# A change to a kernel

A Trainium2 kernel in Tile for eight cores. Each change is traced through the code before it is run; then its result is given, and at the end why.

## The inputs

From the reference program:

~~~python
D_MODEL = 1024
BATCH = 1
SEQ = 1024
DEPTH = 1
DEC_BATCH = 1
DEC_SEQ = 256
PAST_LEN = 128
D_CONV = D_MODEL
CONV_WIDTH = 3
D_MLSTM = D_MODEL
N_MLSTM_HEADS = 4
HEAD_DIM = D_MLSTM // N_MLSTM_HEADS
CHUNK = 128
N_GATE_SLOTS = 4
D_IN = 4 * D_CONV + 5 * D_MLSTM + N_GATE_SLOTS * N_MLSTM_HEADS + 2 * D_MODEL
EPS = 1e-6
NEG_BIG = -1e30
kernel_name = "hybrid_conv_mlstm_bidir_encoder"
_drawn_inputs = setup_float32
def setup_float32(seed: int = 0) -> dict:
    key = jax.random.key(0)
    ks = jax.random.split(key, 20)
    f32 = jnp.float32
    D = D_MODEL
    nrm = lambda k, shape, s: jax.random.normal(k, shape, f32) * s
    forget_base = 3.0 + jnp.linspace(0.0, 3.0, N_MLSTM_HEADS, dtype=f32)
    b_gates = jnp.stack([
        nrm(ks[0], (DEPTH, N_MLSTM_HEADS), 0.1),
        forget_base + nrm(ks[1], (DEPTH, N_MLSTM_HEADS), 0.1),
        nrm(ks[2], (DEPTH, N_MLSTM_HEADS), 0.1),
        forget_base + nrm(ks[3], (DEPTH, N_MLSTM_HEADS), 0.1),
    ], axis=1)
    return {
        "x_prompt": nrm(ks[4], (BATCH, SEQ, D), 1.0),
        "x_sample": nrm(ks[5], (DEC_BATCH, DEC_SEQ, D), 1.0),
        "c_prompt": nrm(ks[6], (BATCH, D), 1.0),
        "c_sample": nrm(ks[7], (DEC_BATCH, D), 1.0),
        "w_ada": nrm(ks[8], (DEPTH, D, 3 * D), 0.1 * D ** -0.5),
        "b_ada": nrm(ks[9], (DEPTH, 3 * D), 0.02),
        "norm_g": 1.0 + nrm(ks[10], (DEPTH, D), 0.02),
        "w_in": nrm(ks[11], (DEPTH, D, D_IN), D ** -0.5),
        "b_gates": b_gates,
        "conv_w": nrm(ks[12], (DEPTH, CONV_WIDTH, D_CONV), CONV_WIDTH ** -0.5),
        "conv_b": nrm(ks[13], (DEPTH, D_CONV), 0.02),
        "mh_norm_g": 1.0 + nrm(ks[14], (DEPTH, D_MLSTM), 0.02),
        "w_proj_conv": nrm(ks[15], (DEPTH, D_CONV, D), D_CONV ** -0.5),
        "w_proj_mlstm": nrm(ks[16], (DEPTH, D_MLSTM, D), D_MLSTM ** -0.5),
        "w_out": nrm(ks[17], (DEPTH, D, D), D ** -0.5),
        "final_norm_g": 1.0 + nrm(ks[18], (D,), 0.02),
    }
def setup_float32(seed=0):
    import zlib
    import numpy as np
    out = dict(_drawn_inputs(seed))
    spreads = {}
    factors = {'b_ada': 6.929,
     'norm_g': 8.0,
     'b_gates': 4.101,
     'conv_b': 172.109,
     'mh_norm_g': 200.0,
     'w_proj_mlstm': 3.117,
     'final_norm_g': 22.149}
    for name, (base, spread) in spreads.items():
        noise = np.random.default_rng([zlib.crc32(name.encode()), seed]).standard_normal(out[name].shape)
        drawn = base * np.exp(spread * noise) if base else spread * noise
        out[name] = jnp.asarray(drawn.astype(out[name].dtype))
    for name, factor in factors.items():
        out[name] = (out[name] * factor).astype(out[name].dtype)
    return out
def setup_inputs():
    return {k: jnp.asarray(v).astype(jnp.bfloat16) for k, v in setup_float32(0).items()}
~~~

## The kernel

This version passes the check below.

~~~python
import numpy as np
import concourse.bass as bass
import concourse.tile as tile
from concourse import mybir
BF = mybir.dt.bfloat16
F16 = mybir.dt.float16
F32 = mybir.dt.float32
ALU = mybir.AluOpType
ACT = mybir.ActivationFunctionType
AX = mybir.AxisListType
EPS = 1e-6
NEG = -1.0e30
NCH = 12
G8 = [list(range(8))]
ALLAX = ("core_a", "core_b", "hbm")
def input_shard_spec():
    return {
        "w_ada": (None, None, ALLAX),
        "b_ada": (None, ALLAX),
    }
def _tables():
    ident = np.eye(128, dtype=np.float32)
    s = np.arange(128)[:, None]
    t = np.arange(128)[None, :]
    mf = np.where(s <= t, 0.0, NEG).astype(np.float32)
    mb = np.where(s >= t, 0.0, NEG).astype(np.float32)
    const = np.concatenate([ident, mf, mb], axis=1)
    sel = np.zeros((2, 256), np.float32)
    sel[0, :128] = 1.0
    sel[1, 128:] = 1.0
    core = np.zeros((8, 128, 4), np.float32)
    for p in range(8):
        core[p, :, 0] = p % 2
        core[p, :, 1] = 1 - p % 2
        core[p, :, 2] = 16.0 * (p % 2)
        core[p, :, 3] = 16.0 * (1 - p % 2)
    return const, ident.astype(np.float16), sel, core
def kernel(tc, ins, outs):
    nc = tc.nc
    const_np, identh_np, sel_np, core_np = _tables()
    const_d = nc.inline_tensor(const_np, name="const_tab")
    identh_d = nc.inline_tensor(identh_np, name="identh_tab")
    sel_d = nc.inline_tensor(sel_np, name="sel_tab")
    core_d = nc.inline_tensor(core_np, name="core_tab")
    V, S, PE, GP, SP = nc.vector, nc.scalar, nc.tensor, nc.gpsimd, nc.sync
    x_p, x_s = ins["x_prompt"], ins["x_sample"]
    w_in = ins["w_in"]
    COL = dict(cb=0, cc=1024, cx=2048, cz=3072, q=4096, k=5120, v=6144, o=7168, mz=8192)
    GPRE, GMERGE = 9216, 9232
    with (
        tc.sbuf_pool(name="sb", bufs=1) as sb,
        tc.sbuf_pool(name="wk", bufs=2) as wk,
        tc.psum_pool(name="ps", bufs=1) as ps,
    ):
        def pmm(shape, dt=F32, name="mm"):
            return ps.tile(shape, dt, tag="mm", bufs=6, name=name)
        def ptr(shape, dt=F32, name="tr"):
            return ps.tile(shape, dt, tag="tr", bufs=2, name=name)
        ET = mybir.EngineType
        order = tc.manual_schedule(engines={ET.PE, ET.DVE, ET.Activation, ET.SP, ET.Pool})
        order.__enter__()
        wada = sb.tile([128, 8, 384], BF, name="wada", tag="wadagm")
        cT = sb.tile([128, 2, 8], BF, name="cT")
        S.dma_start(out=cT[:, 0, :], in_=ins["c_prompt"][0, :].rearrange("(p j) -> p j", j=8))
        S.dma_start(out=cT[:, 1, :], in_=ins["c_sample"][0, :].rearrange("(p j) -> p j", j=8))
        badar = sb.tile([1, 384], BF, name="badar")
        SP.dma_start(out=badar[:], in_=ins["b_ada"][:, :])
        ng8 = sb.tile([8, 128], BF, name="ng8")
        SP.dma_start(out=ng8[:], in_=ins["norm_g"][0, :].rearrange("(i p) -> i p", p=128))
        SP.dma_start(out=wada[:], in_=ins["w_ada"][0].rearrange("(p j) c -> p j c", j=8))
        identh = sb.tile([128, 128], F16, name="identh")
        SP.dma_start(out=identh[:], in_=identh_d[:, :])
        def pvec(name, src, n, dt=BF):
            t_ = sb.tile([128, n], dt, name=name)
            GP.dma_start(out=t_[:], in_=src)
            return t_
        wg16 = sb.tile([128, 8, 16], BF, name="wg16")
        GP.dma_start(out=wg16[:], in_=w_in[0, :, GPRE:GPRE + 16].rearrange("(k p) c -> p k c", p=128))
        bg = sb.tile([128, 16], BF, name="bg")
        GP.dma_start(out=bg[:], in_=ins["b_gates"].rearrange("o a b -> o (a b)").to_broadcast([128, 16]))
        pid = nc.partition_id()
        hh = pid // 2
        rr = pid % 2
        xt = []
        for tb in range(5):
            t_ = sb.tile([128, 1024], BF, name=f"x{tb}", tag=f"x{tb}")
            src = x_p[0, bass.ds(rr * 512 + tb * 128, 128), :] if tb < 4 else x_s[0, bass.ds(rr * 128, 128), :]
            S.dma_start(out=t_[:], in_=src)
            xt.append(t_)
        S.preload_act_table_set("natural_log_exp_and_others")
        ss = sb.tile([128, 6], F32, name="ss")
        V.memset(ss[:], 1024.0)
        epsc = sb.tile([128, 1], F32, name="epsc")
        V.memset(epsc[:], EPS)
        vt = sb.tile([128, 5, 257], BF, name="vt")
        V.memset(vt[:, :, 256:257], 1.0)
        onesr = sb.tile([2, 1], F32, name="onesr")
        V.memset(onesr[:], 1.0)
        onesb = sb.tile([128, 1], BF, name="onesb")
        V.memset(onesb[:], 1.0)
        onesr2 = sb.tile([1, 2], BF, name="onesr2")
        V.memset(onesr2[:], 1.0)
        identb = sb.tile([128, 128], BF, name="identb")
        V.tensor_copy(out=identb[:], in_=identh[:])
        ngb = sb.tile([128, 8], F32, name="ngb")
        hv = V.partition_id() // 2
        pmod = ptr([128, 3, 2], name="pmod")
        png = ptr([128, 8], name="png")
        PE.matmul(png[:], lhsT=ng8[:], rhs=identb[0:8, 0:8], start=True, stop=True)
        V.tensor_copy(out=ngb[:], in_=png[:])
        for i in range(3):
            for j in range(8):
                PE.matmul(pmod[:, i, :], lhsT=wada[:, j, i * 128:(i + 1) * 128], rhs=cT[:, :, j], start=(j == 0), stop=False)
            PE.matmul(pmod[:, i, :], lhsT=badar[:, i * 128:(i + 1) * 128], rhs=onesr2[:], start=False, stop=True)
        mymod = sb.tile([128, 6], F32, name="mymod")
        modi = V.tensor_copy(out=mymod[:].rearrange("p (i c) -> p i c", c=2), in_=pmod[:])
        allmod = sb.tile([128, 8, 6], F32, name="allmod")
        with tc.collective(replica_groups=G8, shared_outs=[allmod[:]], sems=1) as cc:
            cc.remote_dma_broadcast_einops(allmod[:], mymod[:], remote_sem=cc.sems[0], repeat="R p f -> S p R f")
            cc.wait_inc(cc.sems[0], 16, acquire=[allmod[:]])
        def gated(eng, out, in_):
            i_ = eng.dma_start(out=out, in_=in_)
            tc.add_manual_dep(i_.ins, modi.ins.name, mybir.DependencyInfo(mybir.DependencyClass.Sync, mybir.DependencyReason.DATA), reason="after the modulation send")
            return i_
        def wchunk(name):
            return sb.tile([128, 8, 260], BF, name=name, tag="wch", bufs=NCH)
        def wload(name, src, gate_=False):
            t_ = wchunk(name)
            (gated if gate_ else SP.dma_start)(*((SP,) if gate_ else ()), out=t_[:, :, 0:256], in_=src.rearrange("(k p) c -> p k c", p=128))
            return t_
        def wcols(name, off):
            return wload(name, w_in[0, :, bass.ds(hh * 256 + off, 256)], True)
        wvg = wchunk("wvg")
        gated(SP, wvg[:, :, 0:256], w_in[0, :, bass.ds(hh * 256 + COL["v"], 256)].rearrange("(k p) c -> p k c", p=128))
        wkk = wcols("wk", COL["k"])
        xh = sb.tile([2, 1024], BF, name="xh", tag="xhs")
        gated(SP, xh[0:1, :], x_p[0, bass.ds(512 - rr, 1), :])
        gated(SP, xh[1:2, :], x_s[0, bass.ds(128 - rr, 1), :])
        const = sb.tile([128, 384], F32, name="const")
        gated(SP, const[:], const_d[:, :])
        identf = const[:, 0:128]
        ident2 = identf[0:2, 0:2]
        wq = wcols("wq", COL["q"])
        sel = sb.tile([2, 256], F32, name="sel")
        gated(SP, sel[:], sel_d[:, :])
        u01 = sb.tile([128, 4], F32, name="u01")
        gated(SP, u01[:], core_d[bass.ds(pid, 1), :, :].rearrange("o p c -> (o p) c"))
        wmz = wcols("wmz", COL["mz"])
        wo = wcols("wo", COL["o"])
        wcc = wcols("wcc", COL["cc"])
        wcx = wcols("wcx", COL["cx"])
        wcb = wcols("wcb", COL["cb"])
        wcz = wcols("wcz", COL["cz"])
        cw = sb.tile([128, 2, 3], BF, name="cw")
        for i in range(3):
            gated(GP, cw[:, :, i], ins["conv_w"][0, i, bass.ds(hh * 256, 256)].rearrange("(b p) -> p b", p=128))
        cbias = sb.tile([128, 2], BF, name="cbias")
        gated(GP, cbias[:], ins["conv_b"][0, bass.ds(hh * 256, 256)].rearrange("(b p) -> p b", p=128))
        mhg = sb.tile([128, 2], BF, name="mhg")
        gated(GP, mhg[:], ins["mh_norm_g"][0, bass.ds(hh * 256, 256)].rearrange("(b p) -> p b", p=128))
        fgc = sb.tile([128, 8], BF, name="fgc")
        gated(GP, fgc[:], ins["final_norm_g"].rearrange("(i p) -> p i", p=128))
        xo_p = sb.tile([128, 1024], BF, name="xo_p")
        gated(SP, xo_p[:], x_p[0, bass.ds(rr * 512 + hh * 128, 128), :])
        xo_s = sb.tile([32, 1024], BF, name="xo_s")
        gated(SP, xo_s[:], x_s[0, bass.ds(rr * 128 + hh * 32, 32), :])
        wm = [wload(f"wm{i}", w_in[0, :, GMERGE + 256 * i:GMERGE + 256 * (i + 1)]) for i in range(8)]
        wpm = [wload(f"wpm{i}", ins["w_proj_mlstm"][0, :, 256 * i:256 * (i + 1)]) for i in range(4)]
        wpc = [wload(f"wpc{i}", ins["w_proj_conv"][0, :, 256 * i:256 * (i + 1)]) for i in range(4)]
        wou = [wload(f"wou{i}", ins["w_out"][0, :, 256 * i:256 * (i + 1)]) for i in range(4)]
        mhalf = sb.tile([128, 5], F32, name="mhalf")
        GP.memset(mhalf[:], -0.5)
        rstd = sb.tile([128, 6], F32, name="rstd")
        sqj = sb.tile([128, 1024], BF, name="sqj", tag="sqj")
        sqv = sb.tile([128, 1024], BF, name="sqv", tag="u")
        xn = [None] * 6
        hT = sb.tile([128, 8, 642], F16, name="hT")
        pts = [pmm([128, 4, 128], F16, name="pts") for _ in range(2)]
        ptp = [pmm([128, 2, 512], F16, name="ptp") for _ in range(4)]
        def sumsq(tb):
            np_ = 128 if tb < 5 else 2
            xx = xt[tb] if tb < 5 else xh
            if tb in (1, 3):
                V.scalar_tensor_tensor(out=sqv[0:np_, :], in0=xx[:], scalar=1.0, in1=xx[:], op0=ALU.mult, op1=ALU.mult, accum_out=ss[0:np_, tb:tb + 1])
            else:
                S.activation(out=sqj[0:np_, :], in_=xx[:], func=ACT.Square, accum_out=ss[0:np_, tb:tb + 1])
        def normed(g0, g1, dst):
            S.activation(out=rstd[:, g0:g1], in_=ss[:, g0:g1], func=ACT.Ln, scale=1.0 / 1024, bias=epsc[:, 0:1])
            S.activation(out=rstd[:, g0:g1], in_=rstd[:, g0:g1], func=ACT.Exp, scale=-0.5)
            for tb in range(g0, g1):
                np_ = 128 if tb < 5 else 2
                xx = xt[tb] if tb < 5 else xh
                xn[tb] = xx[:].bitcast(F16)
                V.tensor_scalar(out=xn[tb], in0=xx[:], scalar1=rstd[0:np_, tb:tb + 1], scalar2=None, op0=ALU.mult)
                for k in range(8):
                    PE.transpose(dst(tb, k), xn[tb][:, k * 128:(k + 1) * 128], identh[0:np_, 0:np_])
        for tb in range(5):
            sumsq(tb)
            if tb in (1, 3):
                normed(tb - 1, tb + 1, lambda tb_, k: ptp[k // 2][:, k % 2, tb_ * 128:(tb_ + 1) * 128])
        normed(4, 5, lambda tb_, k: pts[k // 4][:, k % 4, :])
        V.tensor_copy(out=wvg[:, :, 256:260], in_=wg16[:].rearrange("p k (s h) -> p k s h", h=4)[:, :, :, bass.ds(hv, 1)].rearrange("p k s o -> p k (s o)"))
        bg4 = sb.tile([128, 4], F32, name="bg4")
        V.tensor_copy(out=bg4[:], in_=bg[:].rearrange("p (s h) -> p s h", h=4)[:, :, bass.ds(hv, 1)].rearrange("p s o -> p (s o)"))
        modv = allmod[:].rearrange("p r (i c) -> p (r i) c", c=2)
        gs = sb.tile([128, 2, 8], F32, name="gs")
        for c in range(2):
            V.scalar_tensor_tensor(out=gs[:, c, :], in0=modv[:, 8:16, c], scalar=1.0, in1=ngb[:], op0=ALU.add, op1=ALU.mult)
        shp = modv[:, 0:8, :]
        def evict(c, k, a, b, src, on_v):
            if on_v:
                V.tensor_scalar(out=hT[:, k, a:b], in0=src, scalar1=gs[:, c, k:k + 1], scalar2=shp[:, k, c:c + 1], op0=ALU.mult, op1=ALU.add)
            else:
                S.activation(out=hT[:, k, a:b], in_=src, func=ACT.Identity, scale=gs[:, c, k:k + 1], bias=shp[:, k, c:c + 1])
        for k in range(8):
            evict(0, k, 0, 512, ptp[k // 2][:, k % 2, :], k < 5)
        for k in range(8):
            evict(1, k, 512, 640, pts[k // 4][:, k % 4, :], k // 4 == 0)
        gate = sb.tile([128, 2, 8], F32, name="gate")
        V.tensor_copy(out=gate[:].rearrange("p c k -> p k c"), in_=modv[:, 16:24, :])
        pth = ptr([128, 8, 2], F16, name="pth")
        sumsq(5)
        normed(5, 6, lambda tb_, k: pth[:, k, :])
        for c in range(2):
            hal = wk.tile([128, 8], F32, name="hal")
            V.tensor_tensor(out=hal[:], in0=pth[:, :, c], in1=gs[:, c, :], op=ALU.mult)
            V.tensor_tensor(out=hT[:, :, 640 + c], in0=hal[:], in1=shp[:, :, c], op=ALU.add)
        hown = sb.tile([128, 8, 160], F16, name="hown")
        gph = GP.partition_id() // 2
        GP.tensor_copy(out=hown[:, :, 0:128], in_=hT[:, :, bass.ds(gph * 128, 128)])
        GP.tensor_copy(out=hown[:, :, 128:160], in_=hT[:, :, bass.ds(gph * 32 + 512, 32)])
        cwf = sb.tile([128, 2, 3], F32, name="cwf")
        V.tensor_scalar(out=cwf[:], in0=cw[:], scalar1=0.5, scalar2=None, op0=ALU.mult)
        cbf = sb.tile([128, 2], F32, name="cbf")
        V.tensor_scalar(out=cbf[:], in0=cbias[:], scalar1=0.5, scalar2=None, op0=ALU.mult)
        mhf = sb.tile([128, 2], F32, name="mhf")
        V.tensor_scalar(out=mhf[:], in0=mhg[:], scalar1=0.25, scalar2=None, op0=ALU.mult)
        fgf = sb.tile([128, 8], F32, name="fgf")
        V.tensor_copy(out=fgf[:], in_=fgc[:])
        ghalf = sb.tile([128, 2, 8], F32, name="ghalf")
        V.tensor_scalar(out=ghalf[:], in0=gate[:], scalar1=0.5, scalar2=None, op0=ALU.mult)
        order.__exit__(None, None, None)
        order = tc.manual_schedule(engines={ET.PE})
        order.__enter__()
        gt = sb.tile([128, 5, 4], F32, name="gt")
        for tb in range(5):
            pv = pmm([128, 260], name="pv")
            for k in range(8):
                PE.matmul(pv[:], lhsT=hT[:, k, tb * 128:(tb + 1) * 128], rhs=wvg[:, k, :], start=(k == 0), stop=(k == 7))
            S.activation(out=vt[:, tb, 0:256], in_=pv[:, 0:256], func=ACT.Copy)
            V.tensor_tensor(out=gt[:, tb, :], in0=pv[:, 256:260], in1=bg4[:], op=ALU.add)
        lf2 = sb.tile([128, 5, 2], F32, name="lf2")
        i2 = sb.tile([128, 5, 2], F32, name="i2")
        g4 = gt[:].rearrange("p t (d s) -> p t d s", s=2)
        V.tensor_copy(out=i2[:], in_=g4[:, :, :, 0])
        nab = wk.tile([128, 5, 2], F32, name="nab")
        fpre = wk.tile([128, 5, 2], F32, name="fpre")
        V.tensor_copy(out=fpre[:], in_=g4[:, :, :, 1])
        V.scalar_tensor_tensor(out=nab[:], in0=fpre[:], scalar=-1.0, in1=fpre[:], op0=ALU.mult, op1=ALU.min)
        S.activation(out=nab[:], in_=nab[:], func=ACT.Exp)
        S.activation(out=nab[:], in_=nab[:], func=ACT.Ln, bias=1.0)
        V.scalar_tensor_tensor(out=lf2[:], in0=fpre[:], scalar=0.0, in1=nab[:], op0=ALU.min, op1=ALU.subtract)
        def proj_T(w_, blk, a, b, p_):
            for k in range(8):
                PE.matmul(p_[:, 0:b - a], lhsT=w_[:, k, blk * 128:(blk + 1) * 128], rhs=hT[:, k, a:b], start=(k == 0), stop=(k == 7))
        CH = ((0, 320), (320, 640))
        zm = sb.tile([128, 2, 640], BF, name="zm", tag="x4")
        def gates_block(blk):
            for a, b in CH:
                pz = pmm([128, 320], name="pz")
                proj_T(wmz, blk, a, b, pz)
                tz = wk.tile([128, 320], F32, name="tz", tag="tz")
                S.activation(out=tz[:], in_=pz[:], func=ACT.Tanh, scale=0.5)
                V.scalar_tensor_tensor(out=tz[:], in0=tz[:], scalar=1.0, in1=pz[:], op0=ALU.add, op1=ALU.mult)
                po = pmm([128, 320], name="po")
                proj_T(wo, blk, a, b, po)
                to = wk.tile([128, 320], F32, name="to", tag="yb")
                S.activation(out=to[:], in_=po[:], func=ACT.Tanh, scale=0.5)
                V.scalar_tensor_tensor(out=zm[:, blk, a:b], in0=to[:], scalar=1.0, in1=tz[:], op0=ALU.add, op1=ALU.mult)
        ytmp = sb.tile([128, 4, 2560], BF, name="ytmp", tag="big2")
        y8c, y8m = (ytmp[:, i, :].rearrange("p (s f) -> p s f", s=8) for i in range(2))
        yac, yam = (ytmp[:, 2 + i, :].rearrange("p (s f) -> p s f", s=8) for i in range(2))
        yc, ym = (v_.rearrange("p (h r) (b t) -> p h r b t", r=2, b=2)[:, :, 0] for v_ in (y8c, y8m))
        def conv_u(blk):
            u = sb.tile([128, 644], F32, name=f"u{blk}", tag="u")
            for a, b in ((0, 321), (321, 642)):
                pc = pmm([128, 321], name="pc")
                proj_T(wcc, blk, a, b, pc)
                ccs = wk.tile([128, 321], F32, name="ccs")
                S.activation(out=ccs[:], in_=pc[:], func=ACT.Copy)
                px = pmm([128, 321], name="px")
                proj_T(wcx, blk, a, b, px)
                if a == 0:
                    V.tensor_tensor(out=u[:, 1:322], in0=ccs[:], in1=px[:], op=ALU.mult)
                else:
                    V.tensor_tensor(out=u[:, 322:513], in0=ccs[:, 0:191], in1=px[:, 0:191], op=ALU.mult)
                    V.tensor_tensor(out=u[:, 515:643], in0=ccs[:, 191:319], in1=px[:, 191:319], op=ALU.mult)
                    hv2 = wk.tile([128, 2], F32, name="hv2")
                    V.tensor_tensor(out=hv2[:], in0=ccs[:, 319:321], in1=px[:, 319:321], op=ALU.mult)
                    V.tensor_scalar(out=u[:, 0:1], in0=hv2[:, 0:1], scalar1=u01[:, 0:1], scalar2=None, op0=ALU.mult)
                    V.tensor_scalar(out=u[:, 513:514], in0=hv2[:, 0:1], scalar1=u01[:, 1:2], scalar2=None, op0=ALU.mult)
                    V.tensor_scalar(out=u[:, 514:515], in0=hv2[:, 1:2], scalar1=u01[:, 0:1], scalar2=None, op0=ALU.mult)
                    V.tensor_scalar(out=u[:, 643:644], in0=hv2[:, 1:2], scalar1=u01[:, 1:2], scalar2=None, op0=ALU.mult)
            y = sb.tile([128, 642], F32, name=f"yconv{blk}")
            S.activation(out=y[:], in_=u[:, 0:642], func=ACT.Identity, scale=cwf[:, blk, 0:1], bias=cbf[:, blk:blk + 1])
            V.scalar_tensor_tensor(out=y[:], in0=u[:, 1:643], scalar=cwf[:, blk, 1:2], in1=y[:], op0=ALU.mult, op1=ALU.add)
            V.scalar_tensor_tensor(out=y[:], in0=u[:, 2:644], scalar=cwf[:, blk, 2:3], in1=y[:], op0=ALU.mult, op1=ALU.add)
            return y
        def conv_y(blk, y):
            for a, b, ya in ((0, 512, 0), (512, 640, 514)):
                n = b - a
                pb = pmm([128, 512], name="pb")
                proj_T(wcb, blk, a, b, pb)
                yb = wk.tile([128, 512], F32, name="yb", tag="yb")
                V.tensor_tensor(out=yb[:, 0:n], in0=y[:, ya:ya + n], in1=pb[:, 0:n], op=ALU.mult)
                pz = pmm([128, 512], name="pcz")
                proj_T(wcz, blk, a, b, pz)
                tz = wk.tile([128, 512], F32, name="tcz", tag="tz")
                S.activation(out=tz[:, 0:n], in_=pz[:, 0:n], func=ACT.Tanh, scale=0.5)
                V.scalar_tensor_tensor(out=tz[:, 0:n], in0=tz[:, 0:n], scalar=1.0, in1=pz[:, 0:n], op0=ALU.add, op1=ALU.mult)
                dst = yc[:, :, blk, 0:128] if a == 0 else yc[:, :, blk, 128:160]
                V.tensor_tensor(out=dst, in0=yb[:, 0:n].rearrange("p (h t) -> p h t", h=4), in1=tz[:, 0:n].rearrange("p (h t) -> p h t", h=4), op=ALU.mult)
        kT = sb.tile([128, 2, 640], F16, name="kT")
        qT = sb.tile([128, 2, 640], F16, name="qT")
        CH = ((0, 320), (320, 640))
        for blk in range(2):
            for a, b in CH:
                p_ = pmm([128, 320], name="pk")
                proj_T(wkk, blk, a, b, p_)
                S.activation(out=kT[:, blk, a:b], in_=p_[:], func=ACT.Copy, scale=1.0 / 16)
        LF = sb.tile([2, 640], F32, name="LF", tag="r0")
        II = sb.tile([2, 640], F32, name="II", tag="r1")
        for src, dst in ((lf2, LF), (i2, II)):
            pr = ptr([2, 512], name="prow")
            for tb in range(4):
                PE.transpose(pr[:, tb * 128:(tb + 1) * 128], src[:, tb, :], identf)
            V.tensor_copy(out=dst[:, 0:512], in_=pr[:])
            pr2 = ptr([2, 128], name="prow2")
            PE.transpose(pr2[:], src[:, 4, :], identf)
            V.tensor_copy(out=dst[:, 512:640], in_=pr2[:])
        Bd = [sb.tile([2, 640], F32, name=f"Bd{d}", tag=f"r{2+d}") for d in range(2)]
        Md = [sb.tile([2, 640], F32, name=f"Md{d}") for d in range(2)]
        Ad = [LF, II]
        SEQ = ((0, 512), (512, 640))
        def dsl(t_, a, b, d):
            v_ = t_[:, a:b]
            return v_ if d == 0 else v_[:, ::-1]
        for d in range(2):
            for a, b in SEQ:
                V.tensor_tensor_scan(out=dsl(Bd[d], a, b, d), data0=onesr[:].to_broadcast([2, b - a]), data1=dsl(LF, a, b, d), initial=0.0, op0=ALU.mult, op1=ALU.add)
                V.tensor_tensor_scan(out=dsl(Md[d], a, b, d), data0=dsl(LF, a, b, d), data1=dsl(II, a, b, d), initial=NEG, op0=ALU.add, op1=ALU.max)
        for d in range(2):
            V.tensor_tensor(out=Ad[d][:], in0=Bd[d][:], in1=Md[d][:], op=ALU.subtract)
        for blk in range(2):
            for a, b in CH:
                p_ = pmm([128, 320], name="pq")
                proj_T(wq, blk, a, b, p_)
                S.activation(out=qT[:, blk, a:b], in_=p_[:], func=ACT.Copy)
        pcol = ptr([128, 5, 4, 2], name="pcol")
        for tb in range(5):
            for d in range(2):
                PE.transpose(pcol[:, tb, d, :], Bd[d][:, tb * 128:(tb + 1) * 128], ident2)
                PE.transpose(pcol[:, tb, 2 + d, :], Md[d][:, tb * 128:(tb + 1) * 128], ident2)
        bcol = sb.tile([128, 5, 2], F32, name="bcol")
        mcol = sb.tile([128, 5, 2], F32, name="mcol")
        for d in range(2):
            V.tensor_copy(out=bcol[:, :, d], in_=pcol[:, :, d, d])
            V.tensor_copy(out=mcol[:, :, d], in_=pcol[:, :, 2 + d, d])
        ib = sb.tile([128, 5, 2], F32, name="ib")
        V.tensor_tensor(out=ib[:], in0=i2[:], in1=bcol[:], op=ALU.subtract)
        pend = ptr([128, 2, 2, 2], name="pend")
        for si, (a, b) in enumerate(SEQ):
            for d in range(2):
                e = b - 1 if d == 0 else a
                PE.matmul(pend[:, si, d, 0:1], lhsT=sel[:, d * 128:(d + 1) * 128], rhs=Bd[d][:, e:e + 1], start=True, stop=True)
                PE.matmul(pend[:, si, d, 1:2], lhsT=sel[:, d * 128:(d + 1) * 128], rhs=Md[d][:, e:e + 1], start=True, stop=True)
        bL = sb.tile([128, 2, 2], F32, name="bL")
        mE = sb.tile([128, 2, 2], F32, name="mE")
        V.tensor_copy(out=bL[:], in_=pend[:, :, :, 0])
        V.tensor_tensor(out=mE[:], in0=pend[:, :, :, 1], in1=bL[:], op=ALU.max)
        mEb = sb.tile([128, 2], BF, name="mEb")
        mEs = sb.tile([128, 2], F32, name="mEs")
        V.tensor_scalar(out=mEs[:], in0=mE[:, :, 0], scalar1=u01[:, 1:2], scalar2=None, op0=ALU.mult)
        V.scalar_tensor_tensor(out=mEs[:], in0=mE[:, :, 1], scalar=u01[:, 0:1], in1=mEs[:], op0=ALU.mult, op1=ALU.add)
        V.tensor_copy(out=mEb[:], in_=mEs[:])
        bLs = sb.tile([128, 2], F32, name="bLs")
        V.tensor_scalar(out=bLs[:], in0=bL[:, :, 0], scalar1=u01[:, 1:2], scalar2=None, op0=ALU.mult)
        V.scalar_tensor_tensor(out=bLs[:], in0=bL[:, :, 1], scalar=u01[:, 0:1], in1=bLs[:], op0=ALU.mult, op1=ALU.add)
        V.tensor_tensor(out=bLs[:], in0=bLs[:], in1=mEb[:], op=ALU.subtract)
        ibs = sb.tile([128, 5], F32, name="ibs")
        V.tensor_scalar(out=ibs[:], in0=ib[:, :, 0], scalar1=u01[:, 1:2], scalar2=None, op0=ALU.mult)
        V.scalar_tensor_tensor(out=ibs[:], in0=ib[:, :, 1], scalar=u01[:, 0:1], in1=ibs[:], op0=ALU.mult, op1=ALU.add)
        wst = sb.tile([128, 5], F32, name="wst")
        S.activation(out=wst[:, 0:4], in_=ibs[:, 0:4], func=ACT.Exp, bias=bLs[:, 0:1])
        S.activation(out=wst[:, 4:5], in_=ibs[:, 4:5], func=ACT.Exp, bias=bLs[:, 1:2])
        gates_block(0)
        kt = sb.tile([128, 5, 256], F16, name="kt", tag="x0")
        vw = sb.tile([128, 5, 257], F16, name="vw", tag="x1")
        for tb in range(5):
            pk_ = ptr([128, 2, 128], F16, name="pkt")
            for blk in range(2):
                PE.transpose(pk_[:, blk, :], kT[:, blk, tb * 128:(tb + 1) * 128], identh[:])
            V.tensor_copy(out=kt[:, tb, :], in_=pk_[:].rearrange("p b c -> p (b c)"))
            V.tensor_scalar(out=vw[:, tb, :], in0=vt[:, tb, :], scalar1=wst[:, tb:tb + 1], scalar2=None, op0=ALU.mult)
        NST = 2 * 2 * 257 + 2
        mystate = sb.tile([128, NST], F16, name="mystate")
        for si, tbs in enumerate(((0, 1, 2, 3), (4,))):
            for blk in range(2):
                pst = pmm([128, 257], name="pst")
                for n_, tb in enumerate(tbs):
                    PE.matmul(pst[:], lhsT=kt[:, tb, blk * 128:(blk + 1) * 128], rhs=vw[:, tb, :], start=(n_ == 0), stop=(n_ == len(tbs) - 1))
                o_ = (si * 2 + blk) * 257
                S.activation(out=mystate[:, o_:o_ + 257], in_=pst[:], func=ACT.Copy, scale=1.0 / 16)
        V.tensor_copy(out=mystate[:, NST - 2:NST].bitcast(BF), in_=mEb[:])
        allst = sb.tile([128, 8, NST], F16, name="allst", tag="big")
        with tc.collective(replica_groups=G8, shared_outs=[allst[:]], sems=1) as cc:
            cc.remote_dma_broadcast_einops(allst[:], mystate[:], remote_sem=cc.sems[0], repeat="R p f -> S p R f")
            cc.wait_inc(cc.sems[0], 16, acquire=[allst[:]])
        Abc = [sb.tile([128, 640], F32, name=f"Abc{d}", tag=f"x{2+d}") for d in range(2)]
        for d in range(2):
            for a, b in SEQ:
                pa = pmm([128, 512], name="pa")
                PE.matmul(pa[:, 0:b - a], lhsT=sel[:, d * 128:(d + 1) * 128], rhs=Ad[d][:, a:b], start=True, stop=True)
                S.activation(out=Abc[d][:, a:b], in_=pa[:, 0:b - a], func=ACT.Copy)
        Wd = {}
        for sj in range(5):
            pS = pmm([128, 512], name="pS")
            a, b = (0, 512) if sj < 4 else (512, 640)
            for blk in range(2):
                PE.matmul(pS[:, 0:b - a], lhsT=kT[:, blk, sj * 128:(sj + 1) * 128], rhs=qT[:, blk, a:b], start=(blk == 0), stop=(blk == 1))
            for d in range(2):
                if sj == 4:
                    lo, hi = 512, 640
                elif d == 0:
                    lo, hi = sj * 128, 512
                else:
                    lo, hi = 0, (sj + 1) * 128
                D = sb.tile([128, hi - lo], BF, name=f"D{sj}_{d}")
                dg = wk.tile([128, 128], F32, name="dg", bufs=3)
                dlo = sj * 128
                V.tensor_tensor(out=dg[:], in0=Abc[d][:, dlo:dlo + 128], in1=const[:, 128 * (1 + d):128 * (2 + d)], op=ALU.add)
                S.activation(out=D[:, dlo - lo:dlo - lo + 128], in_=dg[:], func=ACT.Exp, bias=ib[:, sj, d:d + 1])
                if d == 0 and hi > dlo + 128:
                    S.activation(out=D[:, 128:hi - lo], in_=Abc[d][:, dlo + 128:hi], func=ACT.Exp, bias=ib[:, sj, d:d + 1])
                if d == 1 and dlo > lo:
                    S.activation(out=D[:, 0:dlo - lo], in_=Abc[d][:, lo:dlo], func=ACT.Exp, bias=ib[:, sj, d:d + 1])
                W_ = D
                V.tensor_tensor(out=W_[:], in0=pS[:, lo - a:hi - a], in1=D[:], op=ALU.mult)
                Wd[sj, d] = (W_, lo)
        gates_block(1)
        y0 = conv_u(0)
        conv_y(0, y0)
        pst_t = sb.tile([128, NST], F16, name="pst_t")
        gpid = GP.partition_id()
        GP.tensor_copy(out=pst_t[:], in_=allst[:].rearrange("p (h r) f -> p h r f", r=2)[:, bass.ds(gpid // 2, 1), bass.ds(1 - gpid % 2, 1), :].rearrange("p a o f -> p (a o f)"))
        mrec = sb.tile([128, 2], F32, name="mrec")
        V.tensor_copy(out=mrec[:], in_=pst_t[:, NST - 2:NST].bitcast(BF))
        mt = sb.tile([128, 2, 5], F32, name="mt")
        fac = sb.tile([128, 2, 5], F32, name="fac")
        pfac = sb.tile([128, 2, 5], F32, name="pfac")
        emm = sb.tile([128, 2, 5], F32, name="emm")
        for d in range(2):
            mp = sb.tile([128, 2], F32, name=f"mp{d}")
            V.tensor_scalar(out=mp[:], in0=mrec[:], scalar1=u01[:, d:d + 1], scalar2=None, op0=ALU.mult)
            bp = sb.tile([128, 5], F32, name=f"bp{d}")
            V.tensor_scalar(out=bp[:, 0:4], in0=bcol[:, 0:4, d], scalar1=mp[:, 0:1], scalar2=None, op0=ALU.add)
            V.tensor_scalar(out=bp[:, 4:5], in0=bcol[:, 4:5, d], scalar1=mp[:, 1:2], scalar2=None, op0=ALU.add)
            V.tensor_tensor(out=mt[:, d, :], in0=mcol[:, :, d], in1=bp[:], op=ALU.max)
            V.tensor_tensor(out=fac[:, d, :], in0=mcol[:, :, d], in1=mt[:, d, :], op=ALU.subtract)
            V.tensor_tensor(out=pfac[:, d, :], in0=bp[:], in1=mt[:, d, :], op=ALU.subtract)
        S.activation(out=fac[:], in_=fac[:], func=ACT.Exp)
        S.activation(out=pfac[:], in_=pfac[:], func=ACT.Exp)
        S.activation(out=emm[:], in_=mt[:], func=ACT.Exp, scale=-1.0)
        for d in range(2):
            V.tensor_scalar(out=pfac[:, d, :], in0=pfac[:, d, :], scalar1=u01[:, 2 + d:3 + d], scalar2=None, op0=ALU.mult)
        pden = ptr([128, 5, 3], name="pden")
        def fbp(tb, c0, c1, oF, oB, oP):
            for d, o_ in ((0, oF), (1, oB)):
                js = [4] if tb == 4 else [j for j in range(4) if (j <= tb if d == 0 else j >= tb)]
                for n_, j in enumerate(js):
                    W_, lo = Wd[j, d]
                    PE.matmul(o_, lhsT=W_[:, tb * 128 - lo:(tb + 1) * 128 - lo], rhs=vt[:, j, c0:c1], start=(n_ == 0), stop=(n_ == len(js) - 1))
            for blk in range(2):
                b_ = ((0 if tb < 4 else 1) * 2 + blk) * 257
                PE.matmul(oP, lhsT=qT[:, blk, tb * 128:(tb + 1) * 128], rhs=pst_t[:, b_ + c0:b_ + c1], start=(blk == 0), stop=(blk == 1))
        for tb in range(5):
            fbp(tb, 256, 257, pden[:, tb, 0:1], pden[:, tb, 1:2], pden[:, tb, 2:3])
        dsb = sb.tile([128, 3, 5], F32, name="dsb")
        V.tensor_copy(out=dsb[:].rearrange("p x t -> p t x"), in_=pden[:])
        dn = sb.tile([128, 2, 5], F32, name="dn")
        rd = sb.tile([128, 2, 5], F32, name="rd")
        cf = sb.tile([128, 3, 5], F32, name="cf")
        V.tensor_tensor(out=dn[:], in0=dsb[:, 0:2, :], in1=fac[:], op=ALU.mult)
        V.tensor_tensor(out=rd[:], in0=dsb[:, 2:3, :].to_broadcast([128, 2, 5]), in1=pfac[:], op=ALU.mult)
        V.tensor_tensor(out=dn[:], in0=dn[:], in1=rd[:], op=ALU.add)
        V.scalar_tensor_tensor(out=rd[:], in0=dn[:], scalar=-1.0, in1=emm[:], op0=ALU.mult, op1=ALU.max)
        V.tensor_tensor(out=dn[:], in0=dn[:], in1=rd[:], op=ALU.max)
        V.reciprocal(out=rd[:], in_=dn[:])
        V.tensor_tensor(out=cf[:, 0:2, :], in0=rd[:], in1=fac[:], op=ALU.mult)
        V.tensor_tensor(out=rd[:], in0=rd[:], in1=pfac[:], op=ALU.mult)
        V.tensor_tensor(out=cf[:, 2, :], in0=rd[:, 0, :], in1=rd[:, 1, :], op=ALU.add)
        hss = sb.tile([128, 5], F32, name="hss")
        hms = []
        for tb in range(5):
            pFB = pmm([128, 2, 256], name="pFB")
            pP = pmm([128, 256], name="pP")
            fbp(tb, 0, 256, pFB[:, 0, :], pFB[:, 1, :], pP[:])
            hm = sb.tile([128, 256], F32, name=f"hm{tb}")
            S.activation(out=hm[:], in_=pFB[:, 0, :], func=ACT.Copy, scale=cf[:, 0, tb:tb + 1])
            V.scalar_tensor_tensor(out=hm[:], in0=pFB[:, 1, :], scalar=cf[:, 1, tb:tb + 1], in1=hm[:], op0=ALU.mult, op1=ALU.add)
            V.scalar_tensor_tensor(out=hm[:], in0=pP[:], scalar=cf[:, 2, tb:tb + 1], in1=hm[:], op0=ALU.mult, op1=ALU.add)
            hj = wk.tile([128, 256], F32, name="hj")
            S.activation(out=hj[:], in_=hm[:], func=ACT.Square, accum_out=hss[:, tb:tb + 1])
            hms.append(hm)
        y1 = conv_u(1)
        hrs = sb.tile([128, 5], F32, name="hrs")
        V.tensor_scalar(out=hss[:], in0=hss[:], scalar1=1.0 / 256, scalar2=EPS, op0=ALU.mult, op1=ALU.add)
        GP.tensor_tensor(out=hrs[:], in0=hss[:], in1=mhalf[:], op=ALU.pow)
        conv_y(1, y1)
        xoT = sb.tile([128, 8, 160], BF, name="xoT", tag="r0b")
        for k2 in range(2):
            pxo = pmm([128, 4, 160], BF, name="pxo")
            for k in range(4):
                kk = k2 * 4 + k
                PE.transpose(pxo[:, k, 0:128], xo_p[:, kk * 128:(kk + 1) * 128], identb[:])
                PE.transpose(pxo[:, k, 128:160], xo_s[:, kk * 128:(kk + 1) * 128], identb[0:32, 0:32])
            S.activation(out=xoT[:, k2 * 4:k2 * 4 + 4, :], in_=pxo[:], func=ACT.Copy)
        for tb in range(5):
            hb = wk.tile([128, 256], BF, name="hb")
            S.activation(out=hb[:], in_=hms[tb][:], func=ACT.Copy, scale=hrs[:, tb:tb + 1])
            pt = ptr([128, 2, 128], BF, name="pht")
            for blk in range(2):
                PE.transpose(pt[:, blk, :], hb[:, blk * 128:(blk + 1) * 128], identb[:])
                if tb < 4:
                    V.scalar_tensor_tensor(out=ym[:, tb, blk, 0:128], in0=pt[:, blk, :], scalar=mhf[:, blk:blk + 1], in1=zm[:, blk, tb * 128:(tb + 1) * 128], op0=ALU.mult, op1=ALU.mult)
                else:
                    V.scalar_tensor_tensor(out=ym[:, :, blk, 128:160], in0=pt[:, blk, :].rearrange("p (h t) -> p h t", h=4), scalar=mhf[:, blk:blk + 1], in1=zm[:, blk, 512:640].rearrange("p (h t) -> p h t", h=4), op0=ALU.mult, op1=ALU.mult)
        def a2a(y8, ya, name):
            yv = y8.rearrange("p (h r) f -> p h r f", r=2)
            GP.tensor_copy(out=yv[:, :, 1, :], in_=yv[:, :, 0, :])
            with tc.collective(replica_groups=G8, shared_outs=[ya], sems=1) as cc:
                cc.remote_dma_broadcast_einops(ya, y8, remote_sem=cc.sems[0], rearrange="R p S f -> S p R f")
                cc.wait_inc(cc.sems[0], 16, acquire=[ya])
            yk = sb.tile([128, 4, 2, 160], BF, name=name + "k", tag="r0" if name == "ym" else "r1")
            gr = GP.partition_id() % 2
            GP.tensor_copy(out=yk[:].rearrange("p h b t -> p h (b t)"), in_=ya.rearrange("p (h r) f -> p h r f", r=2)[:, :, bass.ds(gr, 1), :].rearrange("p h o f -> p h (o f)"))
            return yk
        ymk = a2a(y8m, yam, "ym")
        yck = a2a(y8c, yac, "yc")
        gm = sb.tile([128, 16, 160], BF, name="gm", tag="wadagm")
        for m0 in range(0, 16, 3):
            nm = min(3, 16 - m0)
            pg = pmm([128, 3, 160], name="pg")
            for m in range(nm):
                for k in range(8):
                    PE.matmul(pg[:, m, :], lhsT=wm[(m0 + m) // 2][:, k, (m0 + m) % 2 * 128:(m0 + m) % 2 * 128 + 128], rhs=hown[:, k, :], start=(k == 0), stop=(k == 7))
            S.activation(out=gm[:, m0:m0 + nm, :], in_=pg[:, 0:nm, :], func=ACT.Tanh, scale=0.5)
        mg = sb.tile([128, 8, 160], BF, name="mg", tag="r2")
        for m0 in range(0, 8, 3):
            nm = min(3, 8 - m0)
            acc = wk.tile([128, 3, 160], F32, name="acc", tag="tz")
            acc2 = wk.tile([128, 3, 160], F32, name="acc2", tag="yb")
            for y_, w_, g0, dst in ((ymk, wpm, 8, acc), (yck, wpc, 0, acc2)):
                pp = pmm([128, 3, 160], name="pp")
                for m in range(nm):
                    for k in range(8):
                        PE.matmul(pp[:, m, :], lhsT=w_[(m0 + m) // 2][:, k, (m0 + m) % 2 * 128:(m0 + m) % 2 * 128 + 128], rhs=y_[:, k // 2, k % 2, :], start=(k == 0), stop=(k == 7))
                V.scalar_tensor_tensor(out=dst[:, 0:nm, :], in0=gm[:, g0 + m0:g0 + m0 + nm, :], scalar=1.0, in1=pp[:, 0:nm, :], op0=ALU.add, op1=ALU.mult)
            V.tensor_tensor(out=mg[:, m0:m0 + nm, :], in0=acc[:, 0:nm, :], in1=acc2[:, 0:nm, :], op=ALU.add)
        tc.keep_in_program_order(S.preload_act_table_set("natural_log_exp_and_others"))
        ptO = [pmm([128, 512], BF, name="ptO") for _ in range(2)]
        ptS = pmm([32, 1024], BF, name="ptS")
        pss = ptr([128, 1], name="pss")
        pss2 = ptr([32, 1], name="pss2")
        stats = []
        def tail_pe(m):
            sq, rfg = stats[m]
            PE.matmul(pss[:], lhsT=sq[:, 0:128], rhs=onesb[:], start=(m == 0), stop=(m == 7))
            PE.matmul(pss2[:], lhsT=sq[:, 128:160], rhs=onesb[:], start=(m == 0), stop=(m == 7))
            PE.transpose(ptO[m // 4][:, (m % 4) * 128:(m % 4) * 128 + 128], rfg[:, 0:128], identb[:])
            PE.transpose(ptS[:, m * 128:(m + 1) * 128], rfg[:, 128:160], identb[:])
        for m in range(8):
            po = pmm([128, 160], name="pout")
            for k in range(8):
                PE.matmul(po[:], lhsT=wou[m // 2][:, k, (m % 2) * 128:(m % 2) * 128 + 128], rhs=mg[:, k, :], start=(k == 0), stop=(k == 7))
            res = wk.tile([128, 160], F32, name="res", bufs=3)
            V.scalar_tensor_tensor(out=res[:, 0:128], in0=po[:, 0:128], scalar=ghalf[:, 0, m:m + 1], in1=xoT[:, m, 0:128], op0=ALU.mult, op1=ALU.add)
            V.scalar_tensor_tensor(out=res[:, 128:160], in0=po[:, 128:160], scalar=ghalf[:, 1, m:m + 1], in1=xoT[:, m, 128:160], op0=ALU.mult, op1=ALU.add)
            sq = wk.tile([128, 160], BF, name="sq", bufs=3)
            S.activation(out=sq[:], in_=res[:], func=ACT.Square)
            rfg = wk.tile([128, 160], BF, name="rfg", bufs=3)
            V.tensor_scalar(out=rfg[:], in0=res[:], scalar1=fgf[:, m:m + 1], scalar2=None, op0=ALU.mult)
            stats.append((sq, rfg))
            if m > 0:
                tail_pe(m - 1)
        tail_pe(7)
        frr = sb.tile([128, 2], F32, name="frr")
        S.activation(out=frr[:, 0:1], in_=pss[:], func=ACT.Ln, scale=1.0 / 1024, bias=epsc[:, 0:1])
        S.activation(out=frr[:, 0:1], in_=frr[:, 0:1], func=ACT.Exp, scale=-0.5)
        S.activation(out=frr[0:32, 1:2], in_=pss2[:], func=ACT.Ln, scale=1.0 / 1024, bias=epsc[0:32, 0:1])
        S.activation(out=frr[0:32, 1:2], in_=frr[0:32, 1:2], func=ACT.Exp, scale=-0.5)
        obp = [sb.tile([128, 512], BF, name=f"obp{q}") for q in range(2)]
        obs = sb.tile([32, 1024], BF, name="obs")
        os_all = sb.tile([32, 8, 1024], BF, name="os_all", tag="big")
        op_all = sb.tile([128, 2, 8, 512], BF, name="op_all", tag="big2")
        opq = [op_all[:, q] for q in range(2)]
        V.tensor_scalar(out=obp[0][:], in0=ptO[0][:], scalar1=frr[:, 0:1], scalar2=None, op0=ALU.mult)
        S.activation(out=obp[1][:], in_=ptO[1][:], func=ACT.Copy, scale=frr[:, 0:1])
        V.tensor_scalar(out=obs[:], in0=ptS[:], scalar1=frr[0:32, 1:2], scalar2=None, op0=ALU.mult)
        with tc.collective(replica_groups=G8, shared_outs=[op_all[:], os_all[:]], sems=3) as cc:
            for n_, (src, dst) in enumerate(((obp[0], opq[0]), (obp[1], opq[1]), (obs, os_all[:]))):
                cc.remote_dma_broadcast_einops(dst, src[:], remote_sem=cc.sems[n_], repeat="R p f -> S p R f")
            for n_, dst in enumerate((opq[0], opq[1], os_all[:])):
                cc.wait_inc(cc.sems[n_], 16, acquire=[dst])
        dp = outs[0][0].rearrange("(r h p) d -> p h r d", r=2, h=4)
        ds_ = outs[1][0].rearrange("(r h p) d -> p h r d", r=2, h=4)
        for q in range(2):
            for r_ in range(2):
                eng = SP if r_ == 0 else S
                eng.dma_start(out=dp[:, :, r_, q * 512:(q + 1) * 512], in_=opq[q].rearrange("p (h r) d -> p h r d", r=2)[:, :, r_, :])
        for r_ in range(2):
            eng = SP if r_ == 0 else S
            eng.dma_start(out=ds_[:, :, r_, :], in_=os_all[:].rearrange("p (h r) d -> p h r d", r=2)[:, :, r_, :])
        order.__exit__(None, None, None)
~~~

## The check

Each version is built for the chip and then run in the instruction-level simulator with its race detector on. The run must end, and the outputs must be finite and agree with the reference within bounds. A version can fail by a data race, a semaphore race, a deadlock, NaN or inf, wrong values, a read of memory that it has not written, or a refusal by the build. The simulator fills memory that was never written with NaN and refuses most reads of bytes that still belong to an earlier tile. Tile gives a tile its slot at its first write; tiles of one tag take their slots in the order in which the code first writes them, while other ready work may be reordered; a deadlock over slots is found when the kernel is built.

## Change 1, to the kernel above

~~~diff
--- before.py
+++ after.py
@@ -2,6 +2,7 @@
 import concourse.bass as bass
 import concourse.tile as tile
 from concourse import mybir
+from concourse.replica_groups import get_cc_xor_peer_info
 BF = mybir.dt.bfloat16
 F16 = mybir.dt.float16
 F32 = mybir.dt.float32
@@ -607,18 +608,31 @@
         V.tensor_scalar(out=obp[0][:], in0=ptO[0][:], scalar1=frr[:, 0:1], scalar2=None, op0=ALU.mult)
         S.activation(out=obp[1][:], in_=ptO[1][:], func=ACT.Copy, scale=frr[:, 0:1])
         V.tensor_scalar(out=obs[:], in0=ptS[:], scalar1=frr[0:32, 1:2], scalar2=None, op0=ALU.mult)
+        pieces = ((obp[0], opq[0]), (obp[1], opq[1]), (obs, os_all[:]))
         with tc.collective(replica_groups=G8, shared_outs=[op_all[:], os_all[:]], sems=3) as cc:
-            for n_, (src, dst) in enumerate(((obp[0], opq[0]), (obp[1], opq[1]), (obs, os_all[:]))):
-                cc.remote_dma_broadcast_einops(dst, src[:], remote_sem=cc.sems[n_], repeat="R p f -> S p R f")
-            for n_, dst in enumerate((opq[0], opq[1], os_all[:])):
-                cc.wait_inc(cc.sems[n_], 16, acquire=[dst])
+            for arm in tc.SwitchCoreId(engines=[ET.Pool], n=128):
+                rank = arm.logical % 8
+                if rank:
+                    peer = get_cc_xor_peer_info(arm.logical, rank, node_id_4=arm.node_id_4)
+                    for n_, (src, dst) in enumerate(pieces):
+                        cc.remote_dma(dst[:, rank], src[:], remote_sem=cc.sems[n_], pid=peer.peer_pid, routing_id=peer.peer_routing_id, dma_engine_mask=peer.peer_dma_mask)
+                else:
+                    cc.wait_entry_barrier(synchronizes=[op_all[:], os_all[:]])
+                    total = sum(get_cc_xor_peer_info(arm.logical + q, q, node_id_4=arm.node_id_4).peer_dma_mask.bit_count() for q in range(1, 8))
+                    for n_, (src, dst) in enumerate(pieces):
+                        cc.wait_inc(cc.sems[n_], total, acquire=[dst])
         dp = outs[0][0].rearrange("(r h p) d -> p h r d", r=2, h=4)
         ds_ = outs[1][0].rearrange("(r h p) d -> p h r d", r=2, h=4)
         for q in range(2):
-            for r_ in range(2):
-                eng = SP if r_ == 0 else S
-                eng.dma_start(out=dp[:, :, r_, q * 512:(q + 1) * 512], in_=opq[q].rearrange("p (h r) d -> p h r d", r=2)[:, :, r_, :])
-        for r_ in range(2):
-            eng = SP if r_ == 0 else S
-            eng.dma_start(out=ds_[:, :, r_, :], in_=os_all[:].rearrange("p (h r) d -> p h r d", r=2)[:, :, r_, :])
+            c0 = slice(q * 512, (q + 1) * 512)
+            SP.dma_start(out=dp[:, 0, 0, c0], in_=obp[q][:])
+        S.dma_start(out=ds_[:, 0, 0, :], in_=obs[:])
+        for q in range(2):
+            c0 = slice(q * 512, (q + 1) * 512)
+            ov = opq[q].rearrange("p (h r) d -> p h r d", r=2)
+            SP.dma_start(out=dp[:, 1:4, 0, c0], in_=ov[:, 1:4, 0, :])
+            S.dma_start(out=dp[:, :, 1, c0], in_=ov[:, :, 1, :])
+        ov = os_all[:].rearrange("p (h r) d -> p h r d", r=2)
+        SP.dma_start(out=ds_[:, 1:4, 0, :], in_=ov[:, 1:4, 0, :])
+        S.dma_start(out=ds_[:, :, 1, :], in_=ov[:, :, 1, :])
         order.__exit__(None, None, None)
~~~

### Trace

**Step 1. Hunks in order.**
- Import: `get_cc_xor_peer_info` is added.
- The final collective: the three `remote_dma_broadcast_einops` calls and their three waits of 16 become a Pool-only `tc.SwitchCoreId` with 128 arms. Arms with nonzero `rank` issue three `cc.remote_dma`; the rank 0 arm issues `wait_entry_barrier` and three `wait_inc(…, total, …)`. It touches `obp`, `obs`, `op_all` (tag `big2`), `os_all` (tag `big`) and three semaphores.
- Output stores: slot (h=0, r=0) now comes from `obp[q]` and `obs`; h 1..3 of r=0 and all of r=1 come from `op_all` and `os_all`. The queues are SP and S. The stores are outside the switch.

**Step 2. Shapes and slot numbers.** `opq[q] = op_all[:, q]` is [128, 8, 512], so `dst[:, rank]` is [128, 512], the shape of `obp[q][:]`. `os_all[:, rank]` is [32, 1024], the shape of `obs`. The view `"p (h r) d -> p h r d"` with r=2 puts rank p at h = p//2, r = p%2, which are that core's `hh` and `rr`. Rank 1 is h=0, r=1; rank 2 is h=1, r=0; rank 7 is h=3, r=1. `xo_p` loads rows `rr*512 + hh*128`, and `dp` with `(r h p)` writes row r*512 + h*128 + p. The same holds for `ds_`: rr*128 + hh*32. Slot and row agree for all three trips.

**Step 3. Coverage of the stores.** For q=0: `dp[:, 0, 0, 0:512]` from `obp[0]`, `dp[:, 1:4, 0, 0:512]` from slots 2, 4, 6, and `dp[:, :, 1, 0:512]` from slots 1, 3, 5, 7. That is eight blocks without overlap. q=1 repeats this over columns 512:1024. `ds_` is split alike. The two queues write disjoint rows, so the DRAM writes need no order among them. `[128,512]`, `[128,3,512]` and `[128,4,512]` match on both sides. These are SBUF to DRAM DMAs without cast, from SP and ACT, and partitions stay in dim 0 on the SBUF side, so the operands are legal.

**Step 4. Who receives?** The helper takes `(arm.logical, rank, …)`. By its name it gives the peer at logical XOR rank. With rank = logical % 8, logical 1 goes to 0, logical 5 to 0, logical 7 to 0: the rank 0 core of the group in every case. Its body is not printed; the name and the second use agree with this reading. The second use is `get_cc_xor_peer_info(arm.logical + q, q, …)` on rank 0, which asks the same question for sender q, for q = 1..7. So the receiver sums the mask bits that the seven senders will use.

**Step 5. Do the semaphores balance?** Each of `cc.sems[0..2]` on rank 0 gets one transfer from each of seven cores. The wait is for `total`, the sum of seven `bit_count()` values. If each engine in a mask posts one increment, the wait needs all seven transfers complete; an early pass on a part is not possible, as the sum is the full count. The increment code of `cc.remote_dma` is not printed. One semaphore serves one piece, so pieces do not fill each other's counts. Ranks 1 to 7 receive nothing and wait on nothing, so no wait there can hang.

**Step 6. May a sender write before rank 0 has freed its slots?** `op_all` reuses `ytmp`'s place and `os_all` reuses `allst`'s. Rank 0 says `cc.wait_entry_barrier(synchronizes=[op_all[:], os_all[:]])`; senders have no such line, and whether `remote_dma` carries the barrier itself is in code left out. The old broadcast calls had no explicit barrier line either, so nothing printed decides it. This place stays open, with no finding.

**Step 7. Is the local store ordered behind its producers?** `obp[0]` is written by `V.tensor_scalar`, `obp[1]` by `S.activation`, `obs` by `V.tensor_scalar`, all before their stores in program order, and Tile derives the waits. On cores 1 to 7 the Pool sends and the SP and S stores only read `obp` and `obs`; two reads do not conflict.

**Step 8. Rank 0's reads of the gathered tiles.** Slot 0 of `op_all` and `os_all` receives nothing on rank 0, since no arm sends with rank 0. Its stores never name it: `1:4, 0` starts at slot 2 and `:, 1` at slot 1. Slots 1..7 are filled by the peers and acquired by the waits. Rank 0 closes cleanly.

**Step 9. What do ranks 1 to 7 read?** The stores `SP.dma_start(out=dp[:, 1:4, 0, c0], in_=ov[:, 1:4, 0, :])` and `S.dma_start(out=dp[:, :, 1, c0], in_=ov[:, :, 1, :])` are outside the `for arm` loop, so every core runs them. Who writes `op_all` on core 3? Before the change, the broadcasts of all eight cores with `"R p f -> S p R f"` together filled eight slots on all eight cores. Now core 3 is only a sender: its `dst[:, 3]` names the tile on rank 0. No instruction on core 3 writes its own `op_all`, and no peer targets it.

**Step 10. What lies in those bytes?** `op_all` is 2·8·512·2 = 16384 bytes per partition, in tag `big2`. The earlier tile there, `ytmp`, is 4·2560·2 = 20480 bytes, written by `conv_y`, the `ym` products, the GP copies and the two exchanges. So all 16384 bytes on core 3 still hold `ytmp` data. `os_all` is 8·1024·2 = 16384 bytes over `allst`'s 8·1030·2 = 16480, again wholly inside it. Thus the stores on cores 1 to 7 read bytes that still belong to an earlier tile. The values are finite old data, so NaN is not the expected sign.

**Step 11. Could this be harmless?** Only rank 0's result would be right, and it may be the only one compared; the comparison of cores is not printed. Yet the check names the read itself as a failure, apart from the output's value. Does declaring `shared_outs=[op_all[:], os_all[:]]` count as a write on every core? It tells the scheduler of a write, while in the memory of cores 1 to 7 no write lands. The `acquire=[dst]` exists only in the rank 0 arm.

**Step 12. Weighing.** Shapes, row mapping and counts hold; the entry barrier for senders is unprinted. The certain fault, on every schedule, is the unguarded store of `op_all` and `os_all` on seven cores whose copies nobody fills. The forecast is a refused read of an earlier tile's bytes; wrong output on those cores comes second, and a pass remains possible if only rank 0 is examined.

Verdict before the run: it reads memory that it has not written, or goes out of bounds (chance of passing: 33 in 100).

### Result

The version read memory that it had not written, or went out of bounds.

~~~text
concourse.bass_interp.WorkerFailure: Worker process crashed during simulation: 3 (exit code 1), 4 (exit code 1)
Worker 3 raised RuntimeError: Attempt to read data for sbuf tensor op_all_1776 (id: 231) accessed memory that's potentially conflicting with
- ytmp_471 (line 281, id: 89)
(The other workers' errors are in this exception's `raised`, and on stderr.)
~~~

## Why change 1 failed

Another version passed the same check. Against the failing version:

~~~diff
--- before.py
+++ after.py
@@ -608,9 +608,11 @@
         V.tensor_scalar(out=obp[0][:], in0=ptO[0][:], scalar1=frr[:, 0:1], scalar2=None, op0=ALU.mult)
         S.activation(out=obp[1][:], in_=ptO[1][:], func=ACT.Copy, scale=frr[:, 0:1])
         V.tensor_scalar(out=obs[:], in0=ptS[:], scalar1=frr[0:32, 1:2], scalar2=None, op0=ALU.mult)
+        dp = outs[0][0].rearrange("(r h p) d -> p h r d", r=2, h=4)
+        ds_ = outs[1][0].rearrange("(r h p) d -> p h r d", r=2, h=4)
         pieces = ((obp[0], opq[0]), (obp[1], opq[1]), (obs, os_all[:]))
         with tc.collective(replica_groups=G8, shared_outs=[op_all[:], os_all[:]], sems=3) as cc:
-            for arm in tc.SwitchCoreId(engines=[ET.Pool], n=128):
+            for arm in tc.SwitchCoreId(engines=[ET.Pool, ET.SP, ET.Activation], n=128):
                 rank = arm.logical % 8
                 if rank:
                     peer = get_cc_xor_peer_info(arm.logical, rank, node_id_4=arm.node_id_4)
@@ -621,18 +623,16 @@
                     total = sum(get_cc_xor_peer_info(arm.logical + q, q, node_id_4=arm.node_id_4).peer_dma_mask.bit_count() for q in range(1, 8))
                     for n_, (src, dst) in enumerate(pieces):
                         cc.wait_inc(cc.sems[n_], total, acquire=[dst])
-        dp = outs[0][0].rearrange("(r h p) d -> p h r d", r=2, h=4)
-        ds_ = outs[1][0].rearrange("(r h p) d -> p h r d", r=2, h=4)
-        for q in range(2):
-            c0 = slice(q * 512, (q + 1) * 512)
-            SP.dma_start(out=dp[:, 0, 0, c0], in_=obp[q][:])
-        S.dma_start(out=ds_[:, 0, 0, :], in_=obs[:])
-        for q in range(2):
-            c0 = slice(q * 512, (q + 1) * 512)
-            ov = opq[q].rearrange("p (h r) d -> p h r d", r=2)
-            SP.dma_start(out=dp[:, 1:4, 0, c0], in_=ov[:, 1:4, 0, :])
-            S.dma_start(out=dp[:, :, 1, c0], in_=ov[:, :, 1, :])
-        ov = os_all[:].rearrange("p (h r) d -> p h r d", r=2)
-        SP.dma_start(out=ds_[:, 1:4, 0, :], in_=ov[:, 1:4, 0, :])
-        S.dma_start(out=ds_[:, :, 1, :], in_=ov[:, :, 1, :])
+                    for q in range(2):
+                        c0 = slice(q * 512, (q + 1) * 512)
+                        SP.dma_start(out=dp[:, 0, 0, c0], in_=obp[q][:])
+                    S.dma_start(out=ds_[:, 0, 0, :], in_=obs[:])
+                    for q in range(2):
+                        c0 = slice(q * 512, (q + 1) * 512)
+                        ov = opq[q].rearrange("p (h r) d -> p h r d", r=2)
+                        SP.dma_start(out=dp[:, 1:4, 0, c0], in_=ov[:, 1:4, 0, :])
+                        S.dma_start(out=dp[:, :, 1, c0], in_=ov[:, :, 1, :])
+                    ov = os_all[:].rearrange("p (h r) d -> p h r d", r=2)
+                    SP.dma_start(out=ds_[:, 1:4, 0, :], in_=ov[:, 1:4, 0, :])
+                    S.dma_start(out=ds_[:, :, 1, :], in_=ov[:, :, 1, :])
         order.__exit__(None, None, None)
~~~

The stores that follow the switch, such as `SP.dma_start(out=dp[:, 1:4, 0, c0], in_=ov[:, 1:4, 0, :])`, run on every core. The data arrive on one only: `cc.remote_dma(dst[:, rank], ...)` sends from ranks 1 to 7 to rank 0. On the other seven cores nothing writes `op_all`, whose 16384 bytes per partition lie in tag `big2` over `ytmp`'s 20480. Worker 3 therefore reads `ytmp`'s bytes under the name `op_all`, as the message says. It names the tiles but not the instruction; the only reads of `op_all` in the code are the SP and S stores from `ov`.

The count gives no shelter. After the join the wait is for the largest total, with the other arms padded up to it, so these cores proceed without data. In the passing kernel `repeat="R p f -> S p R f"` filled eight slots on every core.

The repair runs the stores inside the rank 0 arm, with SP and Activation added to `engines=`. That cures the bad read: the seven cores no longer store.

The deciding rule, that a read may not touch an earlier tile's bytes, comes from the check and the message. By the code a chip would write stale `ytmp` and `allst` values to those cores' outputs, while rank 0's stay right; whether that matters there is not run.

The trace in hindsight. The forecast was right, and for the real cause: step 9 decided it, and step 10's sizes recount to 16384, 20480 and 16480.

Step 5 is right that ranks 1 to 7 receive nothing but false in that they "wait on nothing": their stores after the join wait for the largest total, which the join pads for them. Its result, no hang on those cores, stands, since worker 3 reached the read.

Step 4 rested on the helper's name and step 6 on unseen code. The message settles neither, though the passing version keeps the same sends and barrier line and runs clean in the simulator. Step 11's doubts are settled: by the message, the `shared_outs` declaration did not give these bytes to `op_all` on worker 3; by the passing version, a store on rank 0 alone satisfies the check.

To carry over. When an all-core broadcast becomes a gather to one core, check each later read of the gathered tile: a read outside that core's arm also runs on the cores whose tile nobody fills.
